# Two-layer decoder forward with gated convolution, windowed attention, memory cross-attention and SwiGLU

A Trainium2 kernel in Tile, and a series of changes to it. Each change is traced through the code, then its result is given.

The kernel keeps activations feature-major in `x` and streams all weights as `NCH` chunks on the SP queue through four `raw` slots. `prepare` splits each group of `SUB` weight tiles into `hi` and `lo`, and `product` accumulates three matmuls per tile in a PSUM bank. Memory keys and values are made first, then a convolution layer and an attention layer follow, each with a feed-forward block in three parts. The attention units are generators that `step` interleaves with the products, and callbacks in `behind` issue many of the other loads after chosen chunks. Tile derives the semaphores from reads and writes and hands out slots per tag; a final sum of squares in `ps` gives the scales `rr` for `y`.

## The inputs

The reference program's inputs, by name, type and shape:

~~~text
x_prompt: float32 [1, 256, 2048]
x_sample: float32 [8, 8, 2048]
mem_prompt: float32 [1, 256, 2048]
state_conv: float32 [1, 8, 2, 1536]
cache_win_k: float32 [1, 8, 128, 4, 64]
cache_win_v: float32 [1, 8, 128, 4, 64]
cache_mem_k: float32 [2, 8, 256, 4, 128]
cache_mem_v: float32 [2, 8, 256, 4, 128]
norm_mix: float32 [2, 2048]
norm_mem: float32 [2, 2048]
w_mem_kv: float32 [2, 2048, 1024]
norm_ffn: float32 [2, 2048]
w_gate: float32 [2, 2048, 5632]
w_up: float32 [2, 2048, 5632]
w_down: float32 [2, 5632, 2048]
conv_w_in: float32 [1, 2048, 5120]
conv_w: float32 [1, 3, 1536]
conv_w_out: float32 [1, 2048, 2048]
attn_w_in: float32 [1, 2048, 2560]
attn_sinks: float32 [1, 24]
attn_w_out: float32 [1, 2048, 2048]
norm_final: float32 [2048]
~~~

## The kernel

This version passes the check below.

~~~python
from contextlib import ExitStack
import numpy as np
import concourse.bass as bass
import concourse.tile as tile
from concourse import mybir
from concourse._compat import with_exitstack
F32 = mybir.dt.float32
F32R = mybir.dt.float32r
AF = mybir.ActivationFunctionType
ALU = mybir.AluOpType
AX = mybir.AxisListType
PSUM = bass.MemoryType.PSUM
P = 128
D = 2048
KT = D // P
TP = 256
TS = 64
T = TP + TS
NB = 8
NM = 256
MH = 4
TW = 1536
NT = TW // P
DFF = 5632
FT = DFF // P
PARTS = (15, 15, 14)
CH = 8
SUB = 4
EPS = 1e-6
NEG = -3.0e38
MIXED = [NT + h for h in range(MH)] + list(range(NT))
OUT_K = ((MIXED,), (MIXED[:10], MIXED[10:]))
def _stream_order():
    order = []
    for i in (1, 0):
        order += [("w_mem_kv", i, k, n) for k in range(KT) for n in range(MH)]
        order += [("w_mem_kv", i, k, MH + n) for k in range(KT) for n in range(MH)]
    conv_n = [3 * NT + h for h in range(MH)]
    for j in range(NT):
        conv_n += [NT + j, 2 * NT + j, j]
    attn_n = list(range(NT, NT + 8)) + list(range(NT))
    for i in range(2):
        w_in, w_out, ns = (("conv_w_in", "conv_w_out", conv_n), ("attn_w_in", "attn_w_out", attn_n))[i]
        order += [(w_in, 0, k, n) for n in ns for k in range(KT)]
        for ks in OUT_K[i]:
            order += [(w_out, 0, k, n) for n in range(KT) for k in ks]
        f0 = 0
        for np_ in PARTS:
            for j in range(f0, f0 + np_):
                order += [("w_gate", i, k, j) for k in range(KT)]
                order += [("w_up", i, k, j) for k in range(KT)]
            order += [("w_down", i, k, n) for n in range(KT) for k in range(f0, f0 + np_)]
            f0 += np_
    return order
ORDER = _stream_order()
NCH = len(ORDER) // CH
assert NCH * CH == len(ORDER)
HEADS = [(12 * p + t, 12 * p + 6 + t) for p in range(2) for t in range(6)]
@with_exitstack
def decoder_kernel(ctx, tc, I, O):
    nc = tc.nc
    wraw = ctx.enter_context(tc.tile_pool(name="wraw", bufs=4))
    whl = ctx.enter_context(tc.tile_pool(name="whl", bufs=6))
    big = ctx.enter_context(tc.tile_pool(name="big", bufs=1))
    cst = ctx.enter_context(tc.tile_pool(name="cst", bufs=1))
    wk = ctx.enter_context(tc.tile_pool(name="wk", bufs=2))
    sm = ctx.enter_context(tc.tile_pool(name="sm", bufs=4))
    mm = ctx.enter_context(tc.tile_pool(name="mm", bufs=3, space=PSUM))
    at = ctx.enter_context(tc.tile_pool(name="at", bufs=5, space=PSUM))
    dram = ctx.enter_context(tc.tile_pool(name="dram", bufs=1, space=bass.MemoryType.DRAM))
    raws, ready = {}, {}
    state = {"raw": 0, "next": 0, "at": 0, "step": 0, "units": 2}
    behind, due = {}, {}
    def fetch(upto):
        while state["raw"] < min(upto, NCH):
            c = state["raw"]
            raws[c] = wraw.tile([P, CH * P], F32, tag="raw", name=f"raw{c}")
            if c:
                ins = nc.sync.dma_start(raws[c], I["w"][c])
            else:
                nc.sync.dma_start(raws[c][:, :SUB * P], I["w"][c][:, :SUB * P])
                load_memory(0, 1)
                ins = nc.sync.dma_start(raws[c][:, SUB * P:], I["w"][c][:, SUB * P:])
            state["raw"] += 1
            if c in behind:
                with tc.issue_after(ins.ins):
                    behind.pop(c)()
    def prepare(upto):
        while state["next"] < min(upto, NCH * CH // SUB):
            g = state["next"]
            c, o = g * SUB // CH, g * SUB % CH * P
            fetch(c + 1)
            part = raws[c][:, o:o + SUB * P]
            hi = whl.tile([P, SUB * P], F32R, tag="hi", name=f"hi{g}")
            lo = whl.tile([P, SUB * P], F32R, tag="lo", name=f"lo{g}")
            nc.scalar.activation(hi, part, AF.Copy)
            nc.vector.tensor_tensor(lo, part, hi.bitcast(F32), ALU.subtract)
            ready[g] = (hi, lo)
            state["next"] += 1
            if g * SUB % CH == 0 and c in due:
                due.pop(c)()
    AHEAD = 4
    def weights(what, n=1):
        i = state["at"]
        assert ORDER[i][0] == what
        state["at"] = i + n
        g = i // SUB
        prepare(g + AHEAD)
        for old in [k for k in ready if k < g]:
            del ready[old]
        hi, lo = ready[g]
        s = slice((i % SUB) * P, (i % SUB + n) * P)
        return hi[:, s], lo[:, s]
    def load(name, shape, eng=nc.gpsimd):
        t = cst.tile(shape, F32, tag=name, name=name)
        eng.dma_start(t, I[name])
        return t
    ones = cst.tile([P, P], F32, tag="ones", name="ones")
    nc.vector.memset(ones, 1.0)
    eps = cst.tile([P, 1], F32, tag="eps", name="eps")
    nc.vector.memset(eps, EPS)
    gains = load("gains", [P, 7 * KT], nc.scalar)
    mem = big.tile([P, KT, NM], F32, tag="xl", name="mem")
    x = big.tile([P, KT, T], F32, tag="x", name="x")
    cmask = cst.tile([P, 384 + 136 + P + 4], F32, tag="cmask", name="cmask")
    mask_p = cmask[:, 0:384]
    mask_s = cmask[:, 384:520]
    ident = cmask[:, 520:648]
    own4 = cmask[:, 648:652]
    convw = cst.tile([P, NT * 3], F32, tag="convw", name="convw")
    cstate = cst.tile([P, NT, NB, 2], F32, tag="cstate", name="cstate")
    sinkp = cst.tile([P, NT, 2], F32, tag="sinkp", name="sinkp")
    sinks = cst.tile([P, 2], F32, tag="sinks", name="sinks")
    def load_memory(k0, k1):
        nc.sync.dma_start(mem[:, k0:k1], I["memT"][:, k0:k1])
    def load_x(k):
        nc.sync.dma_start(x[:, k:k + 4], I["xT"][:, k:k + 4])
    def load_rest():
        for t, name in ((cmask, "cmask"), (convw, "convw"), (cstate, "cstate"), (sinkp, "sinkp"), (sinks, "sinks")):
            nc.sync.dma_start(t, I[name])
    cached = {}
    def load_cached(i, h, which):
        if h == MH:
            i, h = i + 1, 0
        if i < 2:
            cached[which, i, h] = []
            for g in range(2):
                t = wk.tile([P, 4, NM], F32, tag="ca", name=f"{which}{i}_{h}_{g}", bufs=4)
                nc.sync.dma_start(t, I[which][i, h, :, 4 * g:4 * g + 4])
                cached[which, i, h].append(t)
    behind[0] = lambda: (load_memory(1, 2), load_memory(2, 4))
    for c in range(1, 7):
        behind[c] = lambda c=c: load_memory(2 * c + 2, 2 * c + 4)
    rowsq = cst.tile([P, 5, 2], F32, tag="rowsq", name="rowsq")
    def load_rows(j):
        piece = wk.tile([P, 4, NM], F32, tag="ca", name=f"rows{j}", bufs=4)
        flat = piece.rearrange("p a b -> p (a b)")
        nc.sync.dma_start(flat, I["rows"][j // 2, :, j % 2 * (D // 2):(j % 2 + 1) * (D // 2)])
        def square():
            nc.scalar.activation(flat, flat, AF.Square, accum_out=rowsq[:, j // 2, j % 2:j % 2 + 1])
        return square
    def rows_behind(c, j):
        def issue():
            due[c + 1] = load_rows(j)
        behind[c] = issue
    for j in range(4):
        rows_behind(8 + j, j)
    behind[12] = load_rest
    for c in range(4):
        behind[13 + 2 * c] = lambda c=c: load_x(4 * c)
    for j in range(4, 10):
        rows_behind(18 + 2 * (j - 4) if j < 6 else 16 + j, j)
    behind[29] = lambda: load_cached(0, 0, "cmk")
    behind[31] = lambda: load_cached(0, 0, "cmv")
    behind[NCH // 2] = lambda: nc.sync.dma_start(O["wk_c"], I["cwk"][:, 8:])
    behind[NCH // 2 + 8] = lambda: nc.sync.dma_start(O["wv_c"], I["cwv"][:, 8:])
    def gain(row, k):
        return gains[:, row * KT + k:row * KT + k + 1]
    def split_scaled(hi, lo, src, g):
        nc.scalar.activation(hi, src, AF.Copy, scale=g)
        nc.vector.scalar_tensor_tensor(lo, src, g, hi.bitcast(F32), ALU.mult, ALU.subtract)
    def split(hi, lo, src):
        nc.scalar.activation(hi, src, AF.Copy)
        nc.vector.tensor_tensor(lo, src, hi.bitcast(F32), ALU.subtract)
    class SumSq:
        def __init__(self, n, name):
            self.acc, self.n, self.name = None, n, name
        def add(self, src):
            if self.acc is None:
                self.acc = wk.tile([P, 3 * P], F32, tag="acc", name=f"acc_{self.name}", bufs=1)
                nc.gpsimd.tensor_tensor(self.acc[:, :self.n], src, src, ALU.mult)
            else:
                sq = wk.tile([P, T], F32, tag="sq", name=f"sq_{self.name}", bufs=2)
                nc.gpsimd.tensor_tensor(sq[:, :self.n], src, src, ALU.mult)
                nc.gpsimd.tensor_tensor(self.acc[:, :self.n], self.acc[:, :self.n], sq[:, :self.n], ALU.add)
    def rsqrt(out, total, n):
        v = wk.tile([P, T], F32, tag="sq", name="rs_v", bufs=2)[:, :n]
        r = wk.tile([P, T], F32, tag="sq", name="rs_r", bufs=2)[:, :n]
        nc.vector.tensor_scalar(v, total, 1.0 / D, EPS, ALU.mult, ALU.add)
        nc.scalar.activation(r, v, AF.Sqrt)
        nc.vector.reciprocal(r, r)
        nc.vector.tensor_tensor(v, v, r, ALU.mult)
        nc.vector.tensor_tensor(v, v, r, ALU.mult)
        nc.vector.tensor_scalar(v, v, -0.5, 1.5, ALU.mult, ALU.add)
        nc.vector.tensor_tensor(out, r, v, ALU.mult)
    def spread(out, cols, n):
        m = cols.shape[1]
        dg = wk.tile([P, m, P], F32, tag="e", name="dgs", bufs=2)
        nc.vector.tensor_tensor(dg, ident.unsqueeze(1).broadcast_to([P, m, P]), cols.unsqueeze(2).broadcast_to([P, m, P]),
                                ALU.mult)
        ps = at.tile([P, 512], F32, tag="at", name="spread")
        nc.tensor.matmul(ps[:, :n], lhsT=ones, rhs=dg.rearrange("p m q -> p (m q)")[:, :n], start=True, stop=True)
        nc.scalar.activation(out, ps[:, :n], AF.Copy)
    def row_scale(ss):
        n = ss.n
        ps = mm.tile([P, 512], F32, tag="mm", name=f"ss_{ss.name}")
        nc.tensor.matmul(ps[:, :n], lhsT=ones, rhs=ss.acc[:, :n], start=True, stop=True)
        rb = wk.tile([P, T], F32, tag="rb", name=f"rb_{ss.name}", bufs=1)
        rsqrt(rb[:, :n], ps[:, :n], n)
        return rb
    queue, running = [], []
    ROUND = 16
    def step():
        state["step"] += 1
        while queue and len(running) < state["units"]:
            g = queue.pop(0)
            running.append([g, next(g), 0])
        for u in running:
            u[2] += 1
        for kind in range(3):
            for u in list(running):
                wait, at_step, of = u[1]
                if of == kind and u[2] > wait and at_step in (None, state["step"] % ROUND):
                    try:
                        u[1] = next(u[0])
                        u[2] = 0
                    except StopIteration:
                        running.remove(u)
    def finish():
        while queue or running:
            step()
    def product(what, xh, xl, nk, ps, n=T):
        for k in range(nk):
            step()
            hi, lo = weights(what)
            nc.tensor.matmul(ps[:, :n], lhsT=hi, rhs=xh[:, k], start=(k == 0), stop=False)
            nc.tensor.matmul(ps[:, :n], lhsT=hi, rhs=xl[:, k], start=False, stop=False)
            nc.tensor.matmul(ps[:, :n], lhsT=lo, rhs=xh[:, k], start=False, stop=(k == nk - 1))
    def mm_tile(name):
        return mm.tile([P, 512], F32, tag="mm", name=name)
    def at_tile(name):
        return at.tile([P, 512], F32, tag="at", name=name)
    def w320(name, bufs=2, tag=None):
        return wk.tile([P, T], F32, tag=tag or name, name=name, bufs=bufs)
    class Norm:
        def __init__(self, row, name, scale=None):
            self.row = row
            self.ss = None if scale else SumSq(T, name)
            self.scale = scale
            self.h = big.tile([P, KT, T], F32R, tag="xh", name=f"xh_{name}")
            self.l = big.tile([P, KT, T], F32R, tag="xl", name=f"xl_{name}")
            self._rb = None
        def add(self, k):
            split_scaled(self.h[:, k], self.l[:, k], x[:, k], gain(self.row, k))
            if self.ss:
                self.ss.add(x[:, k])
        @property
        def rb(self):
            if self._rb is None:
                self._rb = row_scale(self.ss) if self.ss else self.scale()
            return self._rb
    fetch(1)
    ps = mm_tile("warm")
    for _ in range(8):
        nc.tensor.matmul(ps[:, :P], lhsT=ones, rhs=ones, start=True, stop=True)
    mem_scale = wk.tile([P, T], F32, tag="rb", name="rb_mem", bufs=1)[:, :NM]
    row_col = cst.tile([P, 5], F32, tag="memc", name="row_col")
    mhl = big.tile([P, 2 * KT, NM], F32R, tag="H", name="memhl")
    mh, ml = mhl[:, :KT], mhl[:, KT:]
    kv, kept = {}, {}
    def columns(m0, m1):
        tot = sm.tile([P, 3], F32, tag="rtot", name="rtot", bufs=1)[:, :m1 - m0]
        nc.vector.tensor_tensor(tot, rowsq[:, m0:m1, 0], rowsq[:, m0:m1, 1], ALU.add)
        rsqrt(row_col[:, m0:m1], tot, m1 - m0)
    def first_scale():
        columns(2, 5)
        rb = wk.tile([P, T], F32, tag="rb", name="rb_first", bufs=1)
        spread(rb, row_col[:, 2:5], T)
        return rb
    def keep(i, mkT, mv):
        nc.vector.tensor_tensor(mkT, mkT, mem_scale.unsqueeze(1).broadcast_to([P, MH, NM]), ALU.mult)
        nc.gpsimd.dma_start(O["mk"][i], mkT)
        kept["k"] = dram.tile([P, MH, NM], F32, tag="mkT", name="mkT_kept")
        nc.gpsimd.dma_start(kept["k"], mkT)
        kept["v"] = dram.tile([P, 2, 512], F32, tag="mv", name="mv_kept")
        nc.gpsimd.dma_start(kept["v"], mv)
    for i in (1, 0):
        pk = [at_tile(f"pk{i}_{n}") for n in range(MH)]
        for k in range(KT):
            split_scaled(mh[:, k], ml[:, k], mem[:, k], gain(2 + i, k))
            if not i and k == 2:
                spread(mem_scale, row_col[:, :2], NM)
                keep(1, mkT, mv)
            for n in range(MH):
                hi, lo = weights("w_mem_kv")
                nc.tensor.matmul(pk[n][:, :NM], lhsT=hi, rhs=mh[:, k], start=(k == 0), stop=False)
                nc.tensor.matmul(pk[n][:, :NM], lhsT=hi, rhs=ml[:, k], start=False, stop=False)
                nc.tensor.matmul(pk[n][:, :NM], lhsT=lo, rhs=mh[:, k], start=False, stop=(k == KT - 1))
        mkT = cst.tile([P, MH, NM], F32, tag="mkT", name=f"mkT{i}")
        for n in range(MH):
            if i:
                nc.scalar.activation(mkT[:, n], pk[n][:, :NM], AF.Copy)
            else:
                nc.vector.tensor_tensor(mkT[:, n], pk[n][:, :NM], mem_scale, ALU.mult)
        if not i:
            nc.gpsimd.dma_start(O["mk"][i], mkT)
            norm0 = Norm(0, "mix0", first_scale)
        pv = [mm_tile(f"pv{i}_{m}") for m in range(2)]
        for k in range(KT):
            hi, lo = weights("w_mem_kv", MH)
            for m in range(2):
                s = slice(m * P, (m + 1) * P)
                nc.tensor.matmul(pv[m], lhsT=mh[:, k, s], rhs=hi, start=(k == 0), stop=False)
                nc.tensor.matmul(pv[m], lhsT=mh[:, k, s], rhs=lo, start=False, stop=False)
                nc.tensor.matmul(pv[m], lhsT=ml[:, k, s], rhs=hi, start=False, stop=(k == KT - 1))
            if i and k == 13:
                columns(0, 2)
            if not i:
                norm0.add(k)
        mv = cst.tile([P, 2, 512], F32, tag="mv", name=f"mv{i}")
        for m in range(2):
            nc.vector.tensor_scalar_mul(mv[:, m], pv[m], row_col[:, m:m + 1])
        nc.gpsimd.dma_start(O["mv"][i], mv)
        kv[i] = mkT, mv
    MSCALE = float(P) ** -0.5
    def softmax_rows(ps, name):
        mx = sm.tile([P, 2], F32, tag="c_mx", name=f"mx_{name}")
        nc.vector.tensor_reduce(mx, ps.rearrange("p (b m) -> p b m", b=2), AX.X, ALU.max)
        nm = sm.tile([P, 2], F32, tag="c_nm", name=f"nm_{name}")
        nc.vector.tensor_scalar_mul(nm, mx, -MSCALE)
        e = wk.tile([P, 2, NM], F32, tag="e", name=f"e_{name}", bufs=2)
        tot = sm.tile([P, 2], F32, tag="c_tot", name=f"tot_{name}")
        for b in range(2):
            nc.scalar.activation(e[:, b], ps[:, b * NM:(b + 1) * NM], AF.Exp, bias=nm[:, b:b + 1], scale=MSCALE,
                                 accum_out=tot[:, b:b + 1])
        nc.vector.reciprocal(tot, tot)
        for b in range(2):
            nc.vector.tensor_scalar_mul(e[:, b], e[:, b], tot[:, b:b + 1])
        return e
    def transposed(e, name):
        ps = at_tile(f"pT_{name}")
        for m in range(2):
            for b in range(2):
                nc.tensor.transpose(ps[:, m * NM + b * P:m * NM + (b + 1) * P], e[:, b, m * P:(m + 1) * P], ident)
        pT = wk.tile([P, 2, NM], F32, tag="pT", name=f"pTs_{name}", bufs=2)
        nc.scalar.activation(pT, ps.rearrange("p (m q) -> p m q", m=2), AF.Copy)
        return pT
    def cross_attention(i, h, q, mxh, mxl):
        mkT, mv = kv[i]
        yield 2, 4, 1
        ck = cached.pop(("cmk", i, h))
        sp = at_tile(f"s_{i}_{h}")
        for b in range(2):
            nc.tensor.matmul(sp[:, b * NM:(b + 1) * NM], lhsT=q[:, b * P:(b + 1) * P], rhs=mkT[:, h], start=True, stop=True)
        ep = softmax_rows(sp, f"p{i}_{h}")
        yield -1, None, 2
        ss = at_tile(f"ss_{i}_{h}")
        for b in range(NB):
            c, g = b % 4, b // 4
            nc.tensor.matmul(ss[32 * c:32 * c + 32, g * NM:(g + 1) * NM], lhsT=q[:, TP + 32 * g:TP + 32 * g + 32],
                             rhs=ck[g][:, c], start=True, stop=True)
        load_cached(i, h + 1, "cmk")
        es = softmax_rows(ss, f"s{i}_{h}")
        yield 8, 13, 0
        pT = transposed(ep, f"p{i}_{h}")
        sT = transposed(es, f"s{i}_{h}")
        yield 3, 4, 1
        po = at_tile(f"o_{i}_{h}")
        for m in range(2):
            nc.tensor.matmul(po[:, :TP], lhsT=mv[:, m, h * P:(h + 1) * P], rhs=pT[:, m], start=(m == 0), stop=(m == 1))
        split(mxh[:, h, :TP], mxl[:, h, :TP], po[:, :TP])
        yield -1, None, 2
        cv = cached.pop(("cmv", i, h))
        po = at_tile(f"so_{i}_{h}")
        for g in range(2):
            for m in range(2):
                for c in range(4):
                    nc.tensor.matmul(po[32 * c:32 * c + 32, g * P:(g + 1) * P], lhsT=sT[:, m, g * P + 32 * c:g * P + 32 * c + 32],
                                     rhs=cv[g][:, c, m * P:(m + 1) * P], start=(m == 0), stop=(m == 1))
        load_cached(i, h + 1, "cmv")
        so = wk.tile([P, 2, P], F32, tag="f_u", name=f"so_{i}_{h}", bufs=2)
        nc.vector.tensor_copy(so, po[:, :2 * P].rearrange("p (g d) -> p g d", g=2))
        yield 3, 13, 0
        pt = at_tile(f"soT_{i}_{h}")
        for g in range(2):
            nc.tensor.transpose(pt[:, g * 160:g * 160 + P], so[:, g], ident)
        own = pt[:, :320].rearrange("p (g c y) -> p g c y", g=2, y=40)[:, :, :, :8]
        hs = mxh[:, h, TP:].rearrange("p (g c y) -> p g c y", g=2, y=8)
        ls = mxl[:, h, TP:].rearrange("p (g c y) -> p g c y", g=2, y=8)
        nc.scalar.activation(hs, own, AF.Copy)
        nc.vector.tensor_tensor(ls, own, hs.bitcast(F32), ALU.subtract)
    def residual(n, ps):
        nc.vector.tensor_tensor(x[:, n], x[:, n], ps[:, :T], ALU.add)
    def ffn(i, norm, after):
        f0 = 0
        for pi, npart in enumerate(PARTS):
            hid = big.tile([P, 2 * npart, T], F32R, tag="H", name=f"hid{i}_{pi}")
            hh, hl = hid[:, :npart], hid[:, npart:]
            for j in range(npart):
                pg = mm_tile(f"pg{i}_{f0 + j}")
                product("w_gate", norm.h, norm.l, KT, pg)
                rb = norm.rb
                pu = mm_tile(f"pu{i}_{f0 + j}")
                product("w_up", norm.h, norm.l, KT, pu)
                g = w320("f_g")
                nc.vector.tensor_tensor(g, pg[:, :T], rb, ALU.mult)
                s = w320("f_s")
                nc.scalar.activation(s, g, AF.Silu)
                u = w320("f_u")
                nc.vector.tensor_tensor(u, pu[:, :T], rb, ALU.mult)
                nc.vector.tensor_tensor(s, s, u, ALU.mult)
                split(hh[:, j], hl[:, j], s)
            f0 += npart
            last = f0 == FT
            for n in range(KT):
                pd = mm_tile(f"pd{i}_{pi}_{n}")
                product("w_down", hh, hl, npart, pd)
                residual(n, pd)
                if last:
                    after(n)
    def out_product(what, i, mxh, mxl, norm):
        k0 = 0
        for ks in OUT_K[i]:
            k1 = k0 + len(ks)
            for n in range(KT):
                po = mm_tile(f"po{i}_{n}_{k0}")
                product(what, mxh[:, k0:k1], mxl[:, k0:k1], k1 - k0, po)
                residual(n, po)
                if k1 == KT:
                    norm.add(n)
            finish()
            k0 = k1
    norm = norm0
    mixed = big.tile([P, 2 * KT, T], F32R, tag="H", name="mixed0")
    mxh, mxl = mixed[:, :KT], mixed[:, KT:]
    def scaled(what, norm, name, bufs, tag):
        ps = mm_tile(f"ps_{name}")
        product(what, norm.h, norm.l, KT, ps)
        t = w320(name, bufs, tag)
        nc.vector.tensor_tensor(t, ps[:, :T], norm.rb, ALU.mult)
        return t
    state["step"] = 0
    for h in range(MH):
        q = scaled("conv_w_in", norm, f"cq{h}", 2, "f_s")
        queue.append(cross_attention(0, h, q, mxh, mxl))
    tails = cst.tile([P, NT, 18], F32, tag="tails", name="tails")
    E = 2 + TP
    EW = E + NB * 10
    for j in range(NT):
        c = scaled("conv_w_in", norm, f"c{j}", 2, "f_g")
        u = scaled("conv_w_in", norm, f"u{j}", 2, "f_u")
        cbuf = wk.tile([P, 2, EW], F32, tag="e", name=f"cbuf{j}", bufs=2)
        ext, t = cbuf[:, 0], cbuf[:, 1]
        exs = ext[:, E:].rearrange("p (b y) -> p b y", y=10)
        nc.gpsimd.memset(ext[:, 0:2], 0.0)
        nc.gpsimd.tensor_copy(exs[:, :, 0:2], cstate[:, j])
        nc.vector.tensor_tensor(ext[:, 2:E], c[:, :TP], u[:, :TP], ALU.mult)
        nc.vector.tensor_tensor(exs[:, :, 2:10], c[:, TP:].rearrange("p (b y) -> p b y", y=8),
                                u[:, TP:].rearrange("p (b y) -> p b y", y=8), ALU.mult)
        n = EW - 2
        nc.scalar.activation(t[:, :n], ext[:, 0:n], AF.Copy, scale=convw[:, 3 * j:3 * j + 1])
        nc.vector.scalar_tensor_tensor(t[:, :n], ext[:, 1:1 + n], convw[:, 3 * j + 1:3 * j + 2], t[:, :n], ALU.mult, ALU.add)
        nc.vector.scalar_tensor_tensor(t[:, :n], ext[:, 2:2 + n], convw[:, 3 * j + 2:3 * j + 3], t[:, :n], ALU.mult, ALU.add)
        nc.gpsimd.tensor_copy(tails[:, j, 0:2], ext[:, TP:E])
        nc.gpsimd.tensor_copy(tails[:, j, 2:18].rearrange("p (b y) -> p b y", y=2), exs[:, :, 8:10])
        b = scaled("conv_w_in", norm, f"b{j}", 2, "f_s")
        nc.vector.tensor_tensor(b[:, :TP], b[:, :TP], t[:, :TP], ALU.mult)
        bs = b[:, TP:].rearrange("p (b y) -> p b y", y=8)
        nc.vector.tensor_tensor(bs, bs, t[:, E:EW].rearrange("p (b y) -> p b y", y=10)[:, :, 0:8], ALU.mult)
        split(mxh[:, MH + j], mxl[:, MH + j], b)
    finish()
    nc.gpsimd.dma_start(O["tails"], tails)
    kv[1] = (cst.tile([P, MH, NM], F32, tag="mkT", name="mkT_again"), cst.tile([P, 2, 512], F32, tag="mv", name="mv_again"))
    nc.gpsimd.dma_start(kv[1][0], kept["k"])
    nc.gpsimd.dma_start(kv[1][1], kept["v"])
    fnorm = Norm(4, "ffn0")
    out_product("conv_w_out", 0, mxh, mxl, fnorm)
    norm = None
    def after0(n):
        nonlocal norm
        if n == 0:
            norm = Norm(1, "mix1")
        norm.add(n)
    ffn(0, fnorm, after0)
    mixed = big.tile([P, 2 * KT, T], F32R, tag="H", name="mixed1")
    mxh, mxl = mixed[:, :KT], mixed[:, KT:]
    state["step"] = 0
    kT = wk.tile([P, 2, T], F32, tag="kT", name="kT", bufs=1)
    vT = [w320(f"vT{p}", 2, "f_u") for p in range(2)]
    for dst in ([kT[:, 0], kT[:, 1]], vT):
        for p in range(2):
            ps = mm_tile(f"kv{p}")
            product("attn_w_in", norm.h, norm.l, KT, ps)
            nc.vector.tensor_tensor(dst[p], ps[:, :T], norm.rb, ALU.mult)
    nc.gpsimd.dma_start(O["kT"], kT[:, :, P:])
    for p in range(2):
        nc.gpsimd.dma_start(O["vT"][:, p], vT[p][:, P:])
    vr = wk.tile([P, 4, 2 * P], F32, tag="vr", name="vr", bufs=1)
    for z, (c, n) in enumerate(((0, P), (P, P), (TP, 32), (TP + 32, 32))):
        ps = at_tile(f"vr{z}")
        for p in range(2):
            nc.tensor.transpose(ps[:n, p * P:(p + 1) * P], vT[p][:, c:c + n], ident)
        nc.scalar.activation(vr[:n, z], ps[:n, :2 * P], AF.Copy)
    for h in range(MH):
        q = scaled("attn_w_in", norm, f"aq{h}", 2, "f_s")
        queue.append(cross_attention(1, h, q, mxh, mxl))
    WSCALE = 64.0 ** -0.5
    HV = (slice(0, 64), slice(64, 128))
    def prompt_attention(p, t, q):
        tt = 6 * p + t
        yield 2, 4, 2
        s = wk.tile([P, 2, 384], F32, tag="e", name=f"s{tt}", bufs=2)
        for hf in range(2):
            ps = at_tile(f"as{tt}_{hf}")
            nc.tensor.matmul(ps[:, 0:P], lhsT=q[HV[hf], 0:P], rhs=kT[HV[hf], p, 0:P], start=True, stop=True)
            nc.tensor.matmul(ps[:, P:384], lhsT=q[HV[hf], P:TP], rhs=kT[HV[hf], p, 0:TP], start=True, stop=True)
            nc.vector.scalar_tensor_tensor(s[:, hf], ps[:, :384], WSCALE, mask_p, ALU.mult, ALU.add)
        mx = sm.tile([P, 2, 2], F32, tag="a_mx", name=f"amx{tt}")
        nc.vector.tensor_reduce(mx[:, :, 0], s[:, :, 0:P], AX.X, ALU.max)
        nc.vector.tensor_reduce(mx[:, :, 1], s[:, :, P:], AX.X, ALU.max)
        snk = sinkp[:, tt].unsqueeze(2).broadcast_to([P, 2, 2])
        nc.vector.tensor_tensor(mx, mx, snk, ALU.max)
        es = sm.tile([P, 2, 2], F32, tag="a_es", name=f"aes{tt}")
        nc.vector.tensor_tensor(es, snk, mx, ALU.subtract)
        nc.vector.tensor_scalar_mul(mx, mx, -1.0)
        tot = sm.tile([P, 2, 2], F32, tag="a_tot", name=f"atot{tt}")
        for hf in range(2):
            for blk, c in ((0, slice(0, P)), (1, slice(P, 384))):
                nc.scalar.activation(s[:, hf, c], s[:, hf, c], AF.Exp, bias=mx[:, hf, blk:blk + 1],
                                     accum_out=tot[:, hf, blk:blk + 1])
        nc.scalar.activation(es, es, AF.Exp)
        nc.vector.tensor_tensor(tot, tot, es, ALU.add)
        nc.vector.reciprocal(tot, tot)
        for hf in range(2):
            for blk, c in ((0, slice(0, P)), (1, slice(P, 384))):
                if hf:
                    nc.vector.tensor_scalar_mul(s[:, hf, c], s[:, hf, c], tot[:, hf, blk:blk + 1])
                else:
                    nc.scalar.activation(s[:, hf, c], s[:, hf, c], AF.Copy, scale=tot[:, hf, blk:blk + 1])
        yield 8, 4, 0
        pT = wk.tile([P, 2, 384], F32, tag="pT", name=f"apT{tt}", bufs=2)
        for hf in range(2):
            ps = at_tile(f"apT{tt}_{hf}")
            for z in range(3):
                nc.tensor.transpose(ps[:, z * P:(z + 1) * P], s[:, hf, z * P:(z + 1) * P], ident)
            if hf:
                nc.vector.tensor_copy(pT[:, hf], ps[:, :384])
            else:
                nc.scalar.activation(pT[:, hf], ps[:, :384], AF.Copy)
        yield 8, 4, 2
        po = at_tile(f"ao{tt}")
        for hf in range(2):
            g = slice(p * P + hf * 64, p * P + hf * 64 + 64)
            nc.tensor.matmul(po[HV[hf], 0:TP], lhsT=vr[:, 0, g], rhs=pT[:, hf, 0:TP], start=True, stop=False)
            nc.tensor.matmul(po[HV[hf], P:TP], lhsT=vr[:, 1, g], rhs=pT[:, hf, TP:384], start=False, stop=True)
        split(mxh[:, MH + tt, :TP], mxl[:, MH + tt, :TP], po[:, :TP])
    SW = P + 8
    def sample_attention(p, u, qS, wkc, wvc):
        yield 2, 10, 2
        s = wk.tile([P, 4, SW], F32, tag="e", name=f"bs{p}_{u}", bufs=2)
        for z in range(2):
            ps = at_tile(f"bs{p}_{u}_{z}")
            for y in range(2):
                b = 4 * u + 2 * z + y
                for hf in range(2):
                    o = ps[HV[hf], y * SW:(y + 1) * SW]
                    nc.tensor.matmul(o, lhsT=qS[HV[hf], b], rhs=wkc[HV[hf], b], start=True, stop=True)
            nc.vector.scalar_tensor_tensor(s[:, 2 * z:2 * z + 2], ps[:, :2 * SW].rearrange("p (y k) -> p y k", y=2), WSCALE,
                                           mask_s.unsqueeze(1).broadcast_to([P, 2, SW]), ALU.mult, ALU.add)
        mx = sm.tile([P, 4], F32, tag="b_mx", name=f"bmx{p}_{u}", bufs=2)
        nc.vector.tensor_reduce(mx, s, AX.X, ALU.max)
        nc.vector.tensor_scalar_max(mx, mx, sinks[:, p:p + 1])
        es = sm.tile([P, 4], F32, tag="b_es", name=f"bes{p}_{u}", bufs=2)
        nc.scalar.activation(es, mx, AF.Exp, bias=sinks[:, p:p + 1], scale=-1.0)
        nc.vector.tensor_scalar_mul(mx, mx, -1.0)
        tot = sm.tile([P, 4], F32, tag="b_tot", name=f"btot{p}_{u}", bufs=2)
        for y in range(4):
            nc.scalar.activation(s[:, y], s[:, y], AF.Exp, bias=mx[:, y:y + 1], accum_out=tot[:, y:y + 1])
        nc.vector.tensor_tensor(tot, tot, es, ALU.add)
        nc.vector.reciprocal(tot, tot)
        nc.vector.tensor_tensor(s, s, tot.unsqueeze(2).broadcast_to([P, 4, SW]), ALU.mult)
        sn = wk.tile([P, 4, 8], F32, tag="b_sn", name=f"bsn{p}_{u}", bufs=1)
        nc.vector.tensor_copy(sn, s[:, :, P:])
        yield 8, 10, 0
        pcn = wk.tile([P, 2, 4, 2, 48], F32, tag="pT", name=f"bpc{p}_{u}", bufs=2)
        pc, pn = pcn[:, 0], pcn[:32, 1]
        ps = at_tile(f"bpc{p}_{u}")
        pq = at_tile(f"bpn{p}_{u}")
        nc.tensor.transpose(pq[:32, :P], sn.rearrange("p b y -> p (b y)"), ident)
        for y in range(4):
            nc.tensor.transpose(ps[:, y * P:(y + 1) * P], s[:, y, 0:P], ident)
        for y in range(4):
            nc.vector.tensor_scalar_mul(pn[:, y], pq[:32, :P].rearrange("p (h r) -> p h r", h=2)[:, :, :48], own4[:32, y:y + 1])
        nc.scalar.activation(pc, ps.rearrange("p (y h r) -> p y h r", y=4, h=2)[:, :, :, :48], AF.Copy)
        yield 3, None, 2
        po = at_tile(f"bo{p}_{u}")
        for y in range(4):
            nc.tensor.matmul(po[:, y * 96:(y + 1) * 96], lhsT=wvc[:, 4 * u + y], rhs=pc[:, y].rearrange("p h r -> p (h r)"),
                             start=(y == 0), stop=False, skip_group_check=True)
        nc.tensor.matmul(po[:, :384], lhsT=vr[:32, 2 + u, p * P:(p + 1) * P], rhs=pn.rearrange("p y h r -> p (y h r)"),
                         start=False, stop=True, skip_group_check=True)
        c = slice(TP + 32 * u, TP + 32 * u + 32)
        out = po[:, :384].rearrange("p (b h r) -> p b h r", b=4, h=2)
        for hf in range(2):
            src = out[HV[hf], :, hf].rearrange("p b (t y) -> p b t y", t=6)
            hs = mxh[HV[hf], MH + 6 * p:MH + 6 * p + 6, c].rearrange("p t (b y) -> p b t y", y=8)
            ls = mxl[HV[hf], MH + 6 * p:MH + 6 * p + 6, c].rearrange("p t (b y) -> p b t y", y=8)
            nc.scalar.activation(hs, src, AF.Copy)
            nc.vector.tensor_tensor(ls, src, hs.bitcast(F32), ALU.subtract)
    state["units"] = 5
    for p in range(2):
        qS = wk.tile([P, NB, 64], F32, tag="qS", name=f"qS{p}", bufs=2)
        nc.gpsimd.memset(qS[:, :, 48:], 0.0)
        for t in range(6):
            ps = mm_tile(f"q{p}_{t}")
            product("attn_w_in", norm.h, norm.l, KT, ps)
            q = wk.tile([P, TP], F32, tag="f_g", name=f"qT{p}_{t}", bufs=2)
            nc.vector.tensor_tensor(q, ps[:, :TP], norm.rb[:, :TP], ALU.mult)
            nc.vector.tensor_tensor(qS[:, :, 8 * t:8 * t + 8], ps[:, TP:T].rearrange("p (b y) -> p b y", y=8),
                                    norm.rb[:, TP:].rearrange("p (b y) -> p b y", y=8), ALU.mult)
            queue.append(prompt_attention(p, t, q))
            if t == 3:
                wkc = wk.tile([P, NB, SW], F32, tag="ca", name=f"wkc{p}", bufs=4)
                nc.sync.dma_start(wkc[:, :, :P], I["cwkT"][p])
                nc.gpsimd.tensor_copy(wkc[:, :, P:], kT[:, p, TP:].rearrange("p (b y) -> p b y", y=8))
                wvc = wk.tile([P, NB, P], F32, tag="ca", name=f"wvc{p}", bufs=4)
                nc.sync.dma_start(wvc, I["cwvp"][p])
        for u in range(2):
            queue.append(sample_attention(p, u, qS, wkc, wvc))
    fnorm = Norm(5, "ffn1")
    out_product("attn_w_out", 1, mxh, mxl, fnorm)
    fin = SumSq(T, "fin")
    rr = sm.tile([P, 3], F32, tag="rr", name="rr", bufs=1)
    nc.vector.memset(rr, 0.0)
    last = wk.tile([P, 3 * P], F32, tag="e", name="sq_last", bufs=2)
    nc.vector.memset(last[:, T:], 0.0)
    parts = []
    def after1(n):
        if n < KT - 1:
            fin.add(x[:, n])
            if n == 0:
                nc.gpsimd.memset(fin.acc[:, T:], 0.0)
            ins = nc.scalar.activation(x[:, n], x[:, n], AF.Copy, scale=gain(6, n))
            if n == KT // 2:
                with tc.issue_after(ins.ins):
                    nc.scalar.activation(rr, rr, AF.Sqrt)
        else:
            nc.scalar.activation(last[:, :T], x[:, n], AF.Square)
            nc.vector.tensor_scalar_mul(x[:, n], x[:, n], gain(6, n))
    ffn(1, fnorm, after1)
    ps = at_tile("fin")
    for src in (fin.acc, last):
        for m in range(3):
            nc.tensor.matmul(ps[:, 2 * m:2 * m + 2], lhsT=src[:, m * P:(m + 1) * P], rhs=ones[:, :2], start=(src is not last and m == 0),
                             stop=(src is last and m == 2), skip_group_check=True)
    tot = ps[:, 0:6].rearrange("p (m z) -> p m z", z=2)[:, :, 0]
    v = sm.tile([P, 3], F32, tag="fin_v", name="fin_v", bufs=1)
    a = sm.tile([P, 3], F32, tag="fin_a", name="fin_a", bufs=1)
    nc.scalar.activation(rr, tot, AF.Sqrt, bias=eps, scale=1.0 / D)
    nc.vector.tensor_scalar(v, tot, 1.0 / D, EPS, ALU.mult, ALU.add)
    nc.vector.reciprocal(rr, rr)
    nc.vector.scalar_tensor_tensor(a, v, -0.5, rr, ALU.mult, ALU.mult)
    nc.vector.tensor_tensor(a, a, rr, ALU.mult)
    nc.vector.scalar_tensor_tensor(rr, a, 1.5, rr, ALU.add, ALU.mult)
    yst = big.tile([P, 2, D], F32, tag="xh", name="yst")
    ysm = big.tile([P, 1, D], F32, tag="xl", name="ysm")
    pieces = [(m, c) for m in range(3) for c in range(4)]
    for z, (m, c) in enumerate(pieces):
        r0, n = ((0, P), (P, P), (TP, TS))[m]
        bank = (mm_tile if z % 8 in (4, 5, 6) else at_tile)(f"yT{z}")
        for j in range(4):
            nc.tensor.transpose(bank[:n, j * P:(j + 1) * P], x[:, 4 * c + j, r0:r0 + n], ident)
        out = (yst[:, m] if m < 2 else ysm[:, 0])[:n, c * 512:(c + 1) * 512]
        if z % 2:
            nc.scalar.activation(out, bank[:n], AF.Copy, scale=rr[:n, m:m + 1])
        else:
            nc.vector.tensor_scalar_mul(out, bank[:n], rr[:n, m:m + 1])
        if z < 2:
            nc.sync.dma_start(O["y"][r0:r0 + n, c * 512:(c + 1) * 512], out)
        elif z % 2:
            both = (yst[:, m] if m < 2 else ysm[:, 0])[:n, (c - 1) * 512:(c + 1) * 512]
            nc.sync.dma_start(O["y"][r0:r0 + n, (c - 1) * 512:(c + 1) * 512], both)
def _tiles(w):
    k, n = w.shape
    return w.reshape(k // P, P, n // P, P).transpose(0, 2, 1, 3)
def kernel(**inputs):
    import concourse.bacc as bacc
    from concourse.bass_utils import run_bass_kernel_spmd
    a = {k: np.asarray(v) for k, v in inputs.items()}
    cols = np.concatenate([np.r_[64 * h:64 * h + 64] for pair in HEADS for h in pair])
    aw = a["attn_w_in"]
    aw = np.concatenate([aw[:, :, cols], aw[:, :, TW:]], axis=2)
    ao = a["attn_w_out"]
    ao = np.concatenate([ao[:, cols], ao[:, TW:]], axis=1)
    by = dict(a, attn_w_in=aw, attn_w_out=ao)
    tiles = {}
    w = np.empty((NCH, P, CH, P), np.float32)
    for i, (name, layer, k, n) in enumerate(ORDER):
        if (name, layer) not in tiles:
            tiles[name, layer] = _tiles(by[name][layer])
        w[i // CH, :, i % CH] = tiles[name, layer][k, n]
    def featT(m):
        return np.ascontiguousarray(m.T.reshape(-1, P, m.shape[0]).transpose(1, 0, 2))
    x_all = np.concatenate([a["x_prompt"][0], a["x_sample"].reshape(TS, D)], axis=0)
    g = np.concatenate([a["norm_mix"], a["norm_mem"], a["norm_ffn"], a["norm_final"][None]], axis=0)
    gains = np.ascontiguousarray(g.reshape(7, KT, P).transpose(2, 0, 1)).reshape(P, 7 * KT)
    convw = np.ascontiguousarray(a["conv_w"][0].reshape(3, NT, P).transpose(2, 1, 0)).reshape(P, 3 * NT)
    cstate = np.ascontiguousarray(a["state_conv"][0].reshape(NB, 2, NT, P).transpose(3, 2, 0, 1))
    order = np.array(HEADS)
    sk = a["attn_sinks"][0]
    sinkp = np.ascontiguousarray(np.broadcast_to(sk[order][None], (P, NT, 2)))
    sinks = np.zeros((P, 2), np.float32)
    for p in range(2):
        for hf in range(2):
            sinks[64 * hf:64 * hf + 48, p] = np.repeat(sk[order[6 * p:6 * p + 6, hf]], 8)
    cmk = np.ascontiguousarray(a["cache_mem_k"].transpose(0, 3, 4, 1, 2))
    cmv = np.ascontiguousarray(a["cache_mem_v"].reshape(2, NB, 2, P, MH, P).transpose(0, 4, 3, 1, 2, 5)).reshape(2, MH, P, NB, NM)
    cwk = np.ascontiguousarray(a["cache_win_k"][0].reshape(NB, P, 256))
    cwv = np.ascontiguousarray(a["cache_win_v"][0].reshape(NB, P, 256))
    cwkT = np.ascontiguousarray(cwk.reshape(NB, P, 2, P).transpose(2, 3, 0, 1))
    cwvp = np.ascontiguousarray(cwv.reshape(NB, P, 2, P).transpose(2, 1, 0, 3))
    r = np.arange(P)[:, None]
    c = np.arange(P)[None, :]
    own = np.where(c <= r, 0.0, NEG)
    prev = np.where(c > r, 0.0, NEG)
    cached = np.where(c > r % 8, 0.0, NEG)
    new = np.where(c[:, :8] <= r % 8, 0.0, NEG)
    own4 = np.where(c[:, :4] == r // 8, 1.0, 0.0)
    cmask = np.concatenate([own, prev, own, cached, new, np.eye(P), own4], axis=1).astype(np.float32)
    rows = np.zeros((5, P, D), np.float32)
    rows[:2] = a["mem_prompt"][0].reshape(2, P, D)
    rows[2:].reshape(3 * P, D)[:T] = x_all
    arrays = dict(w=w.reshape(NCH, P, CH * P), rows=rows, memT=featT(a["mem_prompt"][0]), xT=featT(x_all), gains=gains, convw=convw,
                  cstate=cstate, sinkp=sinkp, sinks=sinks, cmk=cmk, cmv=cmv, cwk=cwk, cwv=cwv, cwkT=cwkT, cwvp=cwvp,
                  cmask=cmask)
    outs = dict(y=(T, D), mk=(2, P, MH, NM), mv=(2, P, 2, 512), tails=(P, NT, 18), kT=(P, 2, T - P), vT=(P, 2, T - P),
                wk_c=(NB, 120, 256), wv_c=(NB, 120, 256))
    nc = bacc.Bacc("TRN2", target_bir_lowering=False, num_devices=1)
    I = {k: nc.dram_tensor(f"in_{k}", v.shape, F32, kind="ExternalInput").ap() for k, v in arrays.items()}
    O = {k: nc.dram_tensor(f"out_{k}", s, F32, kind="ExternalOutput").ap() for k, s in outs.items()}
    with tile.TileContext(nc) as tc:
        decoder_kernel(tc, I, O)
    res = run_bass_kernel_spmd(nc, [{f"in_{k}": v for k, v in arrays.items()}], core_ids=[0]).results[0]
    o = {k: np.asarray(res[f"out_{k}"]) for k in outs}
    y = o["y"]
    mk = o["mk"].transpose(0, 3, 2, 1)
    mv = o["mv"].transpose(0, 2, 1, 3).reshape(2, NM, MH, P)
    tails = o["tails"].transpose(2, 1, 0).reshape(18, TW)
    kvT = [o[n].transpose(2, 1, 0).reshape(T - P, 4, 64) for n in ("kT", "vT")]
    win_p = [m[:P][None, None] for m in kvT]
    win_s = [np.concatenate([o[n].reshape(NB, 120, 4, 64), m[P:].reshape(NB, 8, 4, 64)], axis=1)[None]
             for n, m in zip(("wk_c", "wv_c"), kvT)]
    out = (y[:TP][None], y[TP:].reshape(NB, 8, D), tails[:2][None, None], tails[2:].reshape(1, NB, 2, TW),
           win_p[0], win_p[1], win_s[0], win_s[1], mk[:, None], mv[:, None])
    return tuple(np.ascontiguousarray(m) for m in out)
~~~

## The check

Each version is built for the chip and then run in the instruction-level simulator with its race detector on. The run must end, and the outputs must be finite and agree with the reference within bounds. A version can fail by a data race (a PSUM bank conflict among them), a semaphore race, a deadlock, NaN or inf, wrong values, a read of memory that it has not written, or a refusal by the build. The simulator fills memory that was never written with NaN and refuses most reads of bytes that still belong to an earlier tile. Tile gives a tile its slot at its first write; tiles of one tag take their slots in the order in which the code first writes them, while other ready work may be reordered; a deadlock over slots is found when the kernel is built.

## Change 1, to the kernel above

~~~diff
--- before.py
+++ after.py
@@ -148,9 +148,8 @@
                 t = wk.tile([P, 4, NM], F32, tag="ca", name=f"{which}{i}_{h}_{g}", bufs=4)
                 nc.sync.dma_start(t, I[which][i, h, :, 4 * g:4 * g + 4])
                 cached[which, i, h].append(t)
-    behind[0] = lambda: (load_memory(1, 2), load_memory(2, 4))
-    for c in range(1, 7):
-        behind[c] = lambda c=c: load_memory(2 * c + 2, 2 * c + 4)
+    for c in range(1, 8):
+        behind[c] = lambda c=c: load_memory(2 * c, 2 * c + 2)
     rowsq = cst.tile([P, 5, 2], F32, tag="rowsq", name="rowsq")
     def load_rows(j):
         piece = wk.tile([P, 4, NM], F32, tag="ca", name=f"rows{j}", bufs=4)
@@ -642,26 +641,23 @@
     fin = SumSq(T, "fin")
     rr = sm.tile([P, 3], F32, tag="rr", name="rr", bufs=1)
     nc.vector.memset(rr, 0.0)
-    last = wk.tile([P, 3 * P], F32, tag="e", name="sq_last", bufs=2)
-    nc.vector.memset(last[:, T:], 0.0)
+    last = wk.tile([P, T], F32, tag="sq", name="sq_last", bufs=2)
     parts = []
     def after1(n):
         if n < KT - 1:
             fin.add(x[:, n])
-            if n == 0:
-                nc.gpsimd.memset(fin.acc[:, T:], 0.0)
             ins = nc.scalar.activation(x[:, n], x[:, n], AF.Copy, scale=gain(6, n))
             if n == KT // 2:
                 with tc.issue_after(ins.ins):
                     nc.scalar.activation(rr, rr, AF.Sqrt)
         else:
-            nc.scalar.activation(last[:, :T], x[:, n], AF.Square)
+            nc.scalar.activation(last, x[:, n], AF.Square)
             nc.vector.tensor_scalar_mul(x[:, n], x[:, n], gain(6, n))
     ffn(1, fnorm, after1)
     ps = at_tile("fin")
     for src in (fin.acc, last):
-        for m in range(3):
-            nc.tensor.matmul(ps[:, 2 * m:2 * m + 2], lhsT=src[:, m * P:(m + 1) * P], rhs=ones[:, :2], start=(src is not last and m == 0),
+        for m, c in enumerate((0, P, T - P)):
+            nc.tensor.matmul(ps[:, 2 * m:2 * m + 2], lhsT=src[:, c:c + P], rhs=ones[:, :2], start=(src is not last and m == 0),
                              stop=(src is last and m == 2), skip_group_check=True)
     tot = ps[:, 0:6].rearrange("p (m z) -> p m z", z=2)[:, :, 0]
     v = sm.tile([P, 3], F32, tag="fin_v", name="fin_v", bufs=1)
@@ -672,24 +668,18 @@
     nc.vector.scalar_tensor_tensor(a, v, -0.5, rr, ALU.mult, ALU.mult)
     nc.vector.tensor_tensor(a, a, rr, ALU.mult)
     nc.vector.scalar_tensor_tensor(rr, a, 1.5, rr, ALU.add, ALU.mult)
-    yst = big.tile([P, 2, D], F32, tag="xh", name="yst")
-    ysm = big.tile([P, 1, D], F32, tag="xl", name="ysm")
-    pieces = [(m, c) for m in range(3) for c in range(4)]
-    for z, (m, c) in enumerate(pieces):
-        r0, n = ((0, P), (P, P), (TP, TS))[m]
-        bank = (mm_tile if z % 8 in (4, 5, 6) else at_tile)(f"yT{z}")
-        for j in range(4):
-            nc.tensor.transpose(bank[:n, j * P:(j + 1) * P], x[:, 4 * c + j, r0:r0 + n], ident)
-        out = (yst[:, m] if m < 2 else ysm[:, 0])[:n, c * 512:(c + 1) * 512]
-        if z % 2:
-            nc.scalar.activation(out, bank[:n], AF.Copy, scale=rr[:n, m:m + 1])
-        else:
-            nc.vector.tensor_scalar_mul(out, bank[:n], rr[:n, m:m + 1])
-        if z < 2:
-            nc.sync.dma_start(O["y"][r0:r0 + n, c * 512:(c + 1) * 512], out)
-        elif z % 2:
-            both = (yst[:, m] if m < 2 else ysm[:, 0])[:n, (c - 1) * 512:(c + 1) * 512]
-            nc.sync.dma_start(O["y"][r0:r0 + n, (c - 1) * 512:(c + 1) * 512], both)
+    dg = wk.tile([P, 3, P], F32, tag="e", name="dg", bufs=2)
+    nc.vector.tensor_tensor(dg, ident.unsqueeze(1).broadcast_to([P, 3, P]), rr.unsqueeze(2).broadcast_to([P, 3, P]), ALU.mult)
+    pb = at_tile("fin_b")
+    nc.tensor.matmul(pb[:, :TP], lhsT=ones, rhs=dg[:, :2].rearrange("p m q -> p (m q)"), start=True, stop=False,
+                     skip_group_check=True)
+    nc.tensor.matmul(pb[:, TP:T], lhsT=ones, rhs=dg[:, 2, TS:], start=False, stop=True, skip_group_check=True)
+    n0 = 0
+    for z, nn in enumerate((1, 2, 3, 3, 3, 2, 2)):
+        xs = x[:, n0:n0 + nn]
+        nc.vector.tensor_tensor(xs, xs, pb[:, :T].unsqueeze(1).broadcast_to([P, nn, T]), ALU.mult)
+        (nc.scalar if z % 2 else nc.sync).dma_start(O["y"][:, n0:n0 + nn], xs)
+        n0 += nn
 def _tiles(w):
     k, n = w.shape
     return w.reshape(k // P, P, n // P, P).transpose(0, 2, 1, 3)
@@ -743,7 +733,7 @@
     arrays = dict(w=w.reshape(NCH, P, CH * P), rows=rows, memT=featT(a["mem_prompt"][0]), xT=featT(x_all), gains=gains, convw=convw,
                   cstate=cstate, sinkp=sinkp, sinks=sinks, cmk=cmk, cmv=cmv, cwk=cwk, cwv=cwv, cwkT=cwkT, cwvp=cwvp,
                   cmask=cmask)
-    outs = dict(y=(T, D), mk=(2, P, MH, NM), mv=(2, P, 2, 512), tails=(P, NT, 18), kT=(P, 2, T - P), vT=(P, 2, T - P),
+    outs = dict(y=(P, KT, T), mk=(2, P, MH, NM), mv=(2, P, 2, 512), tails=(P, NT, 18), kT=(P, 2, T - P), vT=(P, 2, T - P),
                 wk_c=(NB, 120, 256), wv_c=(NB, 120, 256))
     nc = bacc.Bacc("TRN2", target_bir_lowering=False, num_devices=1)
     I = {k: nc.dram_tensor(f"in_{k}", v.shape, F32, kind="ExternalInput").ap() for k, v in arrays.items()}
@@ -752,7 +742,7 @@
         decoder_kernel(tc, I, O)
     res = run_bass_kernel_spmd(nc, [{f"in_{k}": v for k, v in arrays.items()}], core_ids=[0]).results[0]
     o = {k: np.asarray(res[f"out_{k}"]) for k in outs}
-    y = o["y"]
+    y = o["y"].transpose(2, 1, 0).reshape(T, D)
     mk = o["mk"].transpose(0, 3, 2, 1)
     mv = o["mv"].transpose(0, 2, 1, 3).reshape(2, NM, MH, P)
     tails = o["tails"].transpose(2, 1, 0).reshape(18, TW)
~~~

The change re-spaces the `load_memory` calls over the weight chunks, narrows `last` to `T` columns with a third window starting at `T - P`, and writes `y` feature-major after scaling `x` by a broadcast `pb`. Two things are to be checked: whether every slab of `mem` that `split_scaled` reads is loaded, and whether `dg[:, 2, TS:]` picks the `rr` entries of the last `TS` tokens.

`fetch` calls `load_memory(0, 1)` between the two halves of chunk 0, which fills slab 0. The other calls are `behind[c] = lambda c=c: load_memory(2 * c, 2 * c + 2)` for `c` from 1 to 7, which fill slabs 2-3, 4-5 and so on to 14-15. No entry `behind[0]` is set, so nothing else follows chunk 0. That makes 1 + 14 = 15 slabs of `KT` = 16, and slab 1 has no writer.

The pass `i = 1` runs `split_scaled(mh[:, k], ml[:, k], mem[:, k], gain(2 + i, k))`. At `k` = 1 the activation reads the 256 columns of `mem[:, 1]`. `mem` is the first tile in the `xl` slot, so these bytes were never written, and there is no load to wait for. On a chip the memory keys and values would be wrong too.

In the output stage `rr[q, 2]` belongs to token 192 + q. `dg[:, 2, TS:]` takes q from 64 to 127, tokens 256 to 319, so that place holds. The read of slab 1 comes long before it.

Verdict: it reads memory that it has not written, or goes out of bounds.

Result: the version read memory that it had not written, or went out of bounds.

~~~text
RuntimeError: Attempt to read data for sbuf tensor mem_87 (id: 9) accessed memory that's uninitialized
~~~

## Change 2, to the kernel above

~~~diff
--- before.py
+++ after.py
@@ -187,7 +187,7 @@
             self.acc, self.n, self.name = None, n, name
         def add(self, src):
             if self.acc is None:
-                self.acc = wk.tile([P, 3 * P], F32, tag="acc", name=f"acc_{self.name}", bufs=1)
+                self.acc = wk.tile([P, T], F32, tag="acc", name=f"acc_{self.name}", bufs=1)
                 nc.gpsimd.tensor_tensor(self.acc[:, :self.n], src, src, ALU.mult)
             else:
                 sq = wk.tile([P, T], F32, tag="sq", name=f"sq_{self.name}", bufs=2)
@@ -642,26 +642,23 @@
     fin = SumSq(T, "fin")
     rr = sm.tile([P, 3], F32, tag="rr", name="rr", bufs=1)
     nc.vector.memset(rr, 0.0)
-    last = wk.tile([P, 3 * P], F32, tag="e", name="sq_last", bufs=2)
-    nc.vector.memset(last[:, T:], 0.0)
+    last = wk.tile([P, T], F32, tag="sq", name="sq_last", bufs=2)
     parts = []
     def after1(n):
         if n < KT - 1:
             fin.add(x[:, n])
-            if n == 0:
-                nc.gpsimd.memset(fin.acc[:, T:], 0.0)
             ins = nc.scalar.activation(x[:, n], x[:, n], AF.Copy, scale=gain(6, n))
             if n == KT // 2:
                 with tc.issue_after(ins.ins):
                     nc.scalar.activation(rr, rr, AF.Sqrt)
         else:
-            nc.scalar.activation(last[:, :T], x[:, n], AF.Square)
+            nc.scalar.activation(last, x[:, n], AF.Square)
             nc.vector.tensor_scalar_mul(x[:, n], x[:, n], gain(6, n))
     ffn(1, fnorm, after1)
     ps = at_tile("fin")
     for src in (fin.acc, last):
-        for m in range(3):
-            nc.tensor.matmul(ps[:, 2 * m:2 * m + 2], lhsT=src[:, m * P:(m + 1) * P], rhs=ones[:, :2], start=(src is not last and m == 0),
+        for m, c in enumerate((0, P, T - P)):
+            nc.tensor.matmul(ps[:, 2 * m:2 * m + 2], lhsT=src[:, c:c + P], rhs=ones[:, :2], start=(src is not last and m == 0),
                              stop=(src is last and m == 2), skip_group_check=True)
     tot = ps[:, 0:6].rearrange("p (m z) -> p m z", z=2)[:, :, 0]
     v = sm.tile([P, 3], F32, tag="fin_v", name="fin_v", bufs=1)
~~~

The change trims `acc` and `last` to `T` columns, drops both zero fills, and starts the third sum-of-squares window at `T - P`, keeping the transposing output stage. Two things are to be checked: whether every column of `fin.acc` and `last` that the matmuls read is written, and whether `rr[:n, m:m + 1]` holds, for each `m`, the scales of the tokens starting at `r0`.

`SumSq` is built with `n` = `T` = 320, and its first GpSimd multiply writes `self.acc[:, :self.n]`, all 320 columns of the trimmed tile. `nc.scalar.activation(last, x[:, n], AF.Square)` writes all 320 columns of `last`. The three `lhsT` windows are 0 to 127, 128 to 255 and 192 to 319, so no matmul reads an unwritten column.

A column of `lhsT` becomes a partition of `ps`. Lane q of the third pair, and so of `rr[:, 2]`, belongs to token 192 + q. The output loop takes `r0, n` = 256, 64 for `m` = 2 and transposes `x[:, 4 * c + j, r0:r0 + n]`, so partition q of `bank` is token 256 + q. It is multiplied by `rr[:n, m:m + 1]`, lanes 0 to 63, which hold tokens 192 to 255.

Token 256 therefore gets the scale of prompt token 192, and all 64 sample rows are off by 64 tokens in the same way. For `m` = 0 and 1 the lanes agree. Every number is finite and initialised, so nothing stops the run, and the sample rows of `y` carry another token's inverse RMS.

Verdict: it gives wrong values.

Result: the version gave wrong values.

~~~text
output 0 (1, 256, 2048): relative error 6.050e-06 (under 2e-2 is asked for); farthest at (0, 20, 1317): -3.432446241378784 for -3.429314613342285
output 1 (8, 8, 2048): relative error 3.772e-02 (under 2e-2 is asked for); farthest at (7, 5, 1683): -88.7193832397461 for -98.20313262939453
output 2 (1, 1, 2, 1536): relative error 6.257e-07 (under 2e-2 is asked for); farthest at (0, 0, 1, 223): -84.96342468261719 for -84.96337127685547
output 3 (1, 8, 2, 1536): relative error 7.080e-07 (under 2e-2 is asked for); farthest at (0, 1, 1, 932): 71.55257415771484 for 71.5524673461914
output 4 (1, 1, 128, 4, 64): relative error 5.166e-06 (under 2e-2 is asked for); farthest at (0, 0, 11, 1, 28): 0.03348225727677345 for 0.03328347206115723
[cut]
~~~

## Change 3, to the kernel above

~~~diff
--- before.py
+++ after.py
@@ -660,8 +660,8 @@
     ffn(1, fnorm, after1)
     ps = at_tile("fin")
     for src in (fin.acc, last):
-        for m in range(3):
-            nc.tensor.matmul(ps[:, 2 * m:2 * m + 2], lhsT=src[:, m * P:(m + 1) * P], rhs=ones[:, :2], start=(src is not last and m == 0),
+        for m, (c, n) in enumerate(((0, P), (P, P), (TP, TS))):
+            nc.tensor.matmul(ps[:n, 2 * m:2 * m + 2], lhsT=src[:, c:c + n], rhs=ones[:, :2], start=(src is not last and m == 0),
                              stop=(src is last and m == 2), skip_group_check=True)
     tot = ps[:, 0:6].rearrange("p (m z) -> p m z", z=2)[:, :, 0]
     v = sm.tile([P, 3], F32, tag="fin_v", name="fin_v", bufs=1)
~~~

The change limits the third sum-of-squares matmul to `TS` columns of `fin.acc` and `last` and to as many partitions of `ps`, leaving the zero fills and the later arithmetic unchanged. Two things are to be checked: whether all partitions of `ps` that `tot` feeds to `rr` and `v` are written, and whether the single `start` at `m == 0` lets each column pair accumulate correctly.

The pairs for `m` = 0 and 1 are written on 128 partitions of `ps`. For `m` = 2, `n` is `TS` = 64, so both sources write only `ps[:64, 4:6]`. `tot = ps[:, 0:6].rearrange("p (m z) -> p m z", z=2)[:, :, 0]` keeps columns 0, 2 and 4 on all 128 partitions. The Sqrt into `rr` and the `tensor_scalar` into `v` both read it. In column 4, partitions 64 to 127 are 64 words that no instruction wrote in tile `fin`. Its bank comes from the five `at` slots that the attention tiles used before, among them `bpc` tiles whose four transposes fill 512 columns. The unwritten words still belong to such a tile, so the read is refused.

The `start` at `m == 0` of `fin.acc` covers 128 partitions. By the Trainium skill's page "PSUM — Partial Sum Buffer" it clears the bits of the whole bank there, so the other pairs first overwrite and `last` then adds. The accumulation holds.

`y` uses `rr[:n, m:m + 1]`, lanes 0 to 63 for `m` = 2, so a chip would not be harmed; only the simulator's rule is broken.

Verdict: it reads memory that it has not written, or goes out of bounds.

Result: the version read memory that it had not written, or went out of bounds.

~~~text
RuntimeError: Attempt to read data for psum tensor fin_28879 (id: 539) accessed memory that's potentially conflicting with
  - bpc1_1_18101 (line 252, id: 368)
~~~
